# A change to a kernel

A Trainium2 kernel in raw Bass. Each change is traced through the code before it is run; then its result is given, and at the end why.

## The inputs

From the reference program:

~~~python
D_MODEL = 1024
BATCH = 1
SEQ = 128
DEPTH = 1
DEC_BATCH = 1
DEC_SEQ = 1024
PAST_LEN = 128
F32 = jnp.float32
GRID_W = 64
EPS = 1e-6
NEG = -1e30
M_HEADS = 4
M_WIDTH = D_MODEL // 2
M_DH = M_WIDTH // M_HEADS
M_CHUNK = 64
A_HEADS = 8
A_KV = 2
A_REP = A_HEADS // A_KV
A_DH = (D_MODEL // 2) // A_HEADS
WINDOW = 128
BLOCK = 128
ROPE_BASE = 10000.0
IN_SIZES = (M_WIDTH, M_WIDTH, M_WIDTH, M_WIDTH, 4 * M_HEADS, A_HEADS * A_DH, A_KV * A_DH, A_KV * A_DH)
IN_COLS = 4 * M_WIDTH + 4 * M_HEADS + (A_HEADS + 2 * A_KV) * A_DH
N_KEYS = 128
N_EXPERTS = N_KEYS * N_KEYS
P_HEADS = 8
P_DKEY = 256
P_HALF = P_DKEY // 2
P_TOPK = 16
P_TOKBLK = 128
kernel_name = 'hybrid_mlstm_swa_peer_diffusion_step'
_drawn_inputs = setup_inputs
def setup_inputs(seed: int = 0) -> dict:
    key = jax.random.key(seed)
    ks = jax.random.split(key, 28)
    def nrm(k, shape, s=1.0):
        return (s * jax.random.normal(k, shape)).astype(F32)
    gate_base = jnp.tile(jnp.repeat(jnp.array([0.0, 3.0], F32), M_HEADS), 2)
    return {
        'x_prompt': nrm(ks[0], (BATCH, SEQ, D_MODEL)),
        'x_sample': nrm(ks[1], (DEC_BATCH, DEC_SEQ, D_MODEL)),
        'c': nrm(ks[2], (DEC_BATCH, D_MODEL)),
        'cache_attn_k': nrm(ks[3], (DEC_BATCH, DEPTH, PAST_LEN, A_KV, A_DH)),
        'cache_attn_v': nrm(ks[4], (DEC_BATCH, DEPTH, PAST_LEN, A_KV, A_DH)),
        'state_mlstm_C': nrm(ks[5], (DEC_BATCH, DEPTH, 2, M_HEADS, M_DH, M_DH)),
        'state_mlstm_n': nrm(ks[6], (DEC_BATCH, DEPTH, 2, M_HEADS, M_DH)),
        'state_mlstm_m': nrm(ks[7], (DEC_BATCH, DEPTH, 2, M_HEADS)),
        'c_ctx': nrm(ks[8], (D_MODEL,)),
        'w_ada': nrm(ks[9], (DEPTH, D_MODEL, 6 * D_MODEL), D_MODEL ** -0.5),
        'b_ada': nrm(ks[10], (DEPTH, 6 * D_MODEL), 0.01),
        'norm1_g': 1.0 + nrm(ks[11], (DEPTH, D_MODEL), 0.05),
        'norm2_g': 1.0 + nrm(ks[12], (DEPTH, D_MODEL), 0.05),
        'w_in': nrm(ks[13], (DEPTH, D_MODEL, IN_COLS), D_MODEL ** -0.5),
        'b_gates': gate_base + nrm(ks[14], (DEPTH, 4 * M_HEADS), 0.5),
        'mh_norm_g': 1.0 + nrm(ks[15], (DEPTH, M_WIDTH), 0.05),
        'q_norm_g': 1.0 + nrm(ks[16], (DEPTH, A_DH), 0.05),
        'k_norm_g': 1.0 + nrm(ks[17], (DEPTH, A_DH), 0.05),
        'sink_logits': nrm(ks[18], (DEPTH, A_HEADS)),
        'w_out': nrm(ks[19], (DEPTH, D_MODEL, D_MODEL), D_MODEL ** -0.5),
        'peer_w_q': nrm(ks[20], (DEPTH, D_MODEL, P_HEADS * P_DKEY), D_MODEL ** -0.5),
        'peer_sub_a': nrm(ks[21], (DEPTH, N_KEYS, P_HALF), P_HALF ** -0.5),
        'peer_sub_b': nrm(ks[22], (DEPTH, N_KEYS, P_HALF), P_HALF ** -0.5),
        'peer_u': nrm(ks[23], (DEPTH, N_EXPERTS, D_MODEL), D_MODEL ** -0.5),
        'peer_v': nrm(ks[24], (DEPTH, N_EXPERTS, D_MODEL), P_HEADS ** -0.5),
    }
def setup_inputs(seed=0):
    import zlib
    import numpy as np
    out = dict(_drawn_inputs(seed))
    spreads = {}
    factors = {'state_mlstm_C': 5.638,
     'state_mlstm_n': 8.0,
     'state_mlstm_m': 8.0,
     'mh_norm_g': 3.198,
     'q_norm_g': 7.988,
     'sink_logits': 44.354}
    for name, (base, spread) in spreads.items():
        noise = np.random.default_rng([zlib.crc32(name.encode()), seed]).standard_normal(out[name].shape)
        drawn = base * np.exp(spread * noise) if base else spread * noise
        out[name] = __import__('jax').numpy.asarray(drawn.astype(out[name].dtype))
    for name, factor in factors.items():
        out[name] = (out[name] * factor).astype(out[name].dtype)
    return out
~~~

## The kernel

This version passes the check below. Parts that the changes do not touch are left out, as marked.

~~~python
from contextlib import ExitStack
from itertools import chain
import numpy as np
import concourse.bass as bass
from concourse import mybir
ALU = mybir.AluOpType
ACT = mybir.ActivationFunctionType
AX = mybir.AxisListType
F32 = mybir.dt.float32
U32 = mybir.dt.uint32
P = 128
D = 1024
KD = D // P
TILES = 9
COND = 2
MH, MW = 4, 512
AH, AKV, ADH = 8, 2, 64
QKH = AH + AKV
PH, TOPK = 8, 16
SLOTS = PH * TOPK
GROUP = 8
NSIDE = 2 * PH
# ... lines 23 to 29 left out
NC = 2
# ... lines 31 to 36 left out
    def __init__(self, eng, sem, per=0, t=0, tick=None):
# ... lines 38 to 55 left out
def conditioning(nc, g, io):
# ... lines 57 to 59 left out
    with ExitStack() as ctx:
        def sb(name, shape, dt=F32):
            return ctx.enter_context(nc.sbuf_tensor(name, shape, dt))
# ... lines 63 to 81 left out
        with nc.Block() as block:
            @block.sync
            def _(sp):
# ... lines 85 to 88 left out
            def _(act):
# ... lines 90 to 110 left out
            def _(pool):
# ... lines 112 to 119 left out
            def _(pe):
# ... lines 121 to 137 left out
                for i, dst in enumerate((shiftT, scaleT)):
# ... lines 139 to 144 left out
            def _(dve):
# ... lines 146 to 238 left out
def gate_columns(pe, g, dst, d, ti, ends):
    end = P - 1 if d == 0 else 0
    side = slice(32 * d, 32 * d + MH)
    for h in range(MH if ends else 0):
        pe.matmul(dst[:, P + h:P + h + 1], g.sel[side, h, :],
                  g.inter[side, ti * P + end:ti * P + end + 1], start=True, stop=True)
# ... lines 245 to 260 left out
def back_rows(dve, g, c):
# ... lines 262 to 275 left out
    for r in range(2):
        part = slice(32 * r, 32 * r + MH)
        end = P - 1 if r == 0 else 0
        last = dve.tensor_tensor(g.ends[part, r], chunks(g.inter[part, :])[:, :, end].unsqueeze(1).to_broadcast([MH, MH, TILES]),
                                 g.ident[part, part].unsqueeze(2).to_broadcast([MH, MH, TILES]), ALU.mult)
    last.then_inc(g.s_rows, 1)
def project_in(nc, g, io):
# ... lines 283 to 286 left out
    with ExitStack() as ctx:
        def sb(name, shape, dt=F32):
            return ctx.enter_context(nc.sbuf_tensor(name, shape, dt))
# ... lines 290 to 301 left out
        heads = sb("in_heads", [P, QKH * ADH + AKV * ADH + 4 * MH])
# ... lines 303 to 322 left out
        s_xr = sem("in_x_rms_ready")
# ... lines 324 to 330 left out
        s_xn = sem("in_xn_ready")
# ... lines 332 to 356 left out
        with nc.Block() as block:
            @block.sync
            def _(sp):
# ... lines 360 to 433 left out
            def _(pool):
# ... lines 435 to 437 left out
                def normalise(t):
                    pool.wait_ge(s_x, t * 16 + 16)
                    pool.wait_ge(s_xr, t)
                    pool.tensor_tensor(xn[:], xn[:], rms[:, QKH:QKH + 1].to_broadcast([P, D]), ALU.mult).then_inc(s_xn, 1)
                def swap(t):
                    pool.wait_ge(s_normed, t + 1)
                    src = heads[:, 0:QKH * ADH].rearrange("p (h s c) -> p h s c", s=2, c=ADH // 4)
# ... lines 445 to 452 left out
                for d in range(2):
                    pool.tensor_copy(g.rfix[d][:], g.rows[d][:, 0:P]).then_inc(s_xn, 1)
# ... lines 455 to 462 left out
            def _(pe):
                def turn_x(t):
                    pe.wait_ge(s_xn, t)
# ... lines 466 to 474 left out
                def tile(t, par, first=False, last=False):
                    if not first:
                        pe.wait_ge(s_hT0, t)
                        pe.wait_ge(s_hT1, t)
                    for b, (c0, n) in enumerate(((C_A, 512), (C_R, REST), (C_Q, 512), (C_K, 512), (C_V, 512), (C_O, 512))):
                        if first and b != 1:
                            i = max(b - 1, 0)
                            pe.wait_ge(g.s_w_in[i], W_IN_BASE[i] + W_IN_DONE)
                        if b >= 3 or not first:
                            if b < 2:
                                pe.wait_ge(s_za, t * 4 - 2 + b)
                            elif b == 2:
                                pe.wait_ge(s_za, t * 4)
                            elif b < 5:
# ... lines 489 to 491 left out
                        for k in range(KD):
# ... lines 493 to 495 left out
                            if last and k == EACH and b == 3:
                                pe.wait_ge(s_ae, len(PARTS))
                                pe.wait_ge(s_xn, TILES + 1)
# ... lines 499 to 511 left out
                        if b == 4:
                            if not first:
# ... lines 514 to 518 left out
                    if not first:
                        pe.wait_ge(s_aqTe, t)
                        pe.wait_ge(s_attTd, t)
                    for h in range(AH // 2):
                        pe.transpose(aqTp[:, h * P:(h + 1) * P], heads[:, h * P:(h + 1) * P], g.ident[:])
                    mm = pe.transpose(akTp[:, 0:P], heads[:, AH * ADH:QKH * ADH], g.ident[:])
# ... lines 525 to 539 left out
                for t in range(TILES):
                    tile(t, t % 2, first=t == 0, last=t == TILES - 1)
            @block.scalar
            def _(act):
# ... lines 544 to 552 left out
                def tile(t, par, first=False, last=False):
# ... lines 554 to 560 left out
                    if not first:
# ... lines 562 to 572 left out
                    elif not first:
                        gate_logs(act, g, t - 1, s_attTd)
                    if not first:
# ... lines 576 to 584 left out
                    if first:
# ... lines 586 to 613 left out
                for t in range(TILES):
                    tile(t, t % 2, first=t == 0, last=t == TILES - 1)
            @block.vector
            def _(dve):
# ... lines 618 to 629 left out
                def tile(t, par, first=False, seed=False, last=False):
# ... lines 631 to 637 left out
                    if not first:
                        dve.wait_ge(s_attT, t)
                    dve.tensor_copy(heads[:, 0:NQ].rearrange("p (r g d) -> p g r d", g=AKV, d=ADH),
                                    zp[0][:].rearrange("p (g r d) -> p g r d", g=AKV, d=ADH)).then_inc(s_zd, 1)
                    dve.wait_ge(s_z, t * 6 + 2)
                    dve.tensor_copy(heads[:, NQ:NQ + REST], zp[1][:, 0:REST]).then_inc(s_zd, 1)
# ... lines 644 to 646 left out
                    c.link(dve.tensor_tensor(sqh, heads[:, 0:NK], heads[:, 0:NK], ALU.mult))
                    hv = heads[:, 0:NK].rearrange("p (h d) -> p h d", d=ADH)
# ... lines 649 to 653 left out
                    dve.reciprocal(rms[:], rms[:]).then_inc(s_xr, 1)
                    dve.wait_ge(s_xr, t + 1)
                    c.link(dve.tensor_tensor(hv, hv, rms[:, 0:QKH].unsqueeze(2).to_broadcast([P, QKH, ADH]), ALU.mult))
                    if first:
                        dve.wait_ge(s_small, 32)
                        dve.wait_ge(s_gz, 3)
                    dve.tensor_tensor(heads[:, 0:NK], heads[:, 0:NK], g10[:], ALU.mult).then_inc(s_normed, 1)
# ... lines 661 to 666 left out
                    if first:
                        ca.link(dve.tensor_copy(g.new_kv[:], heads[:, NQ:NQ + 2 * AKV * ADH]))
# ... lines 669 to 675 left out
                    dve.tensor_tensor(heads[:, 0:NK], heads[:, 0:NK], turned[:], ALU.add).then_inc(s_rope, 1)
                    dve.wait_ge(s_rope, t + 1)
                    ins = dve.tensor_copy(g.av[:, t + 1, :], heads[:, NK:NK + AKV * ADH])
# ... lines 679 to 693 left out
                    if not first and not last:
# ... lines 695 to 702 left out
                def add_gate_bias(gv):
                    return dve.tensor_tensor(gv, heads[:, (QKH + AKV) * ADH:].rearrange("p (d s r) -> p s d r", d=2, s=2),
# ... lines 705 to 720 left out
                def ada_take(n):
# ... lines 722 to 725 left out
                    elif PARTS[n] == 4:
# ... lines 727 to 735 left out
                for t in range(TILES):
                    tile(t, t % 2, first=t == 0, seed=t == 1, last=t == TILES - 1)
def mix_and_experts(nc, g, io):
    GROUP = 8
    PAIRS = SLOTS // NC
    SUBS = 15
    UNITS = 2 * TILES
    ML = 3 * UNITS
    LEAD = 6
    FIRST = 3
    NG = NSIDE // 4
    TURN = 6
    ROWS = TURN + 11
    PART = TURN + 28
# ... lines 750 to 755 stand in the diff
    FILL = 8
    LOW = -3.0e38
    def tiles(t):
        return (t, 0 if t == 0 else TILES - t)
    def second(t):
        return TURN + 14 if t else LEAD_STEPS - 11
    def parts(t):
# ... lines 763 to 779 stand in the diff
                return half, k - at
        return None, 0
    def due(t, r):
        if t == STREAMED - 1:
            return r < WQ_AT
        return t == 0 and r < SUBS or 17 <= r < 23 or r >= 51 or r % 2
    def pace(t, r):
        if t == STREAMED - 1:
            return int(r < 17 or r >= WQ_AT - 1) + int(r >= 48 and r % 2)
        return 1 + int(t == 0 and r % 8 == 2)
    def buffer_of(m):
        if m < HQ:
            return m % 4
        if m < NSIDE:
            return (0, 1, 4, 5)[m % 4]
# ... lines 795 to 803 left out
    def kv_next(u):
        for v in range(u + 1, UNITS):
# ... lines 806 to 812 left out
    def drive(begin, pair, mixer, route, mlstm):
        cells = mlstm()
        for _ in range(LEAD):
# ... lines 816 to 822 left out
        for k in range(LEAD_STEPS):
            for _ in range(cells_beside(k)):
                next(cells, None)
            next(steps)
        for _ in cells:
            pass
        begin()
        for t in range(TILES):
            left = steps_of(t) - steps_ahead(t) + (PART if t + 1 < TILES else 0)
            for r in range(PAIRS):
                pair(t, r)
                for _ in range(min(pace(t, r), left)):
# ... lines 835 to 838 left out
            for _ in range(left):
                next(steps)
    with ExitStack() as ctx:
        def sb(name, shape, dt=F32, **kw):
            return ctx.enter_context(nc.sbuf_tensor(name, shape, dt, **kw))
# ... lines 844 to 850 left out
        ring = [sb(f"fx_ring{i}", [P, 2 * D]) for i in range(GROUP)]
        h2r1 = [sb(f"fx_h2_1_{i}", [P, D]) for i in range(NC)]
        gate2 = sb("fx_gate2", [P, D])
        h2r = [[sb(f"fx_h2_0_{i}", [P, D]) for i in range(NC)], h2r1]
# ... lines 855 to 866 left out
        x1r = sc[:, 0:NSIDE // 2, :].rearrange("p s k -> p (s k)")
# ... lines 868 to 879 left out
        top = sb("rt_top", [P, PH, TOPK])
        pos = sb("rt_pos", [P, PH, TOPK], U32)
# ... lines 882 to 885 left out
        gsum = sb("rt_gsum", [P, PH])
        gex = sb("rt_gexp", [P, PH, TOPK])
        w_out = g.w_out
        with g.early as early:
            def esb(name, shape, dt=F32):
                return early.enter_context(nc.sbuf_tensor(name, shape, dt, side="right"))
            wq = [esb(f"rt_wq{i}", [P, HALF])[:] for i in range(WQ)] + [x[:] for x in h2r[0]]
# ... lines 893 to 898 left out
            mhg = esb("at_mh_g", [P, KD // 2])
            gate1 = esb("at_gate1", [P, D])
            s = [esb(f"at_s{i}", [P, 4 * P]) for i in range(2)]
            pT = [esb(f"at_pT{i}", [P, 4 * P]) for i in range(2)]
            nmx = esb("at_negmax", [P, AH])
            rs = esb("at_sum", [P, AH])
            mx = esb("at_max", [P, AH])
            es = esb("at_sink_exp", [P, AH])
            hq = esb("at_h_square", [P, MW])
            sg = esb("at_sigmoid", [P, MW])
            hr = esb("at_hrms", [P, MH])
            mix = esb("at_mix", [P, D])
            mixT = esb("at_mixT", [P, KD, P])
            x1 = esb("at_x1", [P, D])
            xn = esb("at_xn", [P, D])
# ... lines 914 to 919 stand in the diff
        qP = [psum(f"rt_qP{i}") for i in range(2)]
        cP = psum("rt_cP", (P, 4, P))
        sT = acc[0][:].rearrange("p (h n) -> p h n", n=P)
        oE = acc[0][:].rearrange("p (h n) -> p h n", n=256)
        R = [x[:].rearrange("p (h n) -> p h n", n=256) for x in (acc[1], qP[0], qP[1])]
        misc = cP[:].rearrange("p h n -> p (h n)")
        qP0, cP0 = ST, aP[:].rearrange("p (h n) -> p h n", n=P)
        s_ldq, s_ldk = g.s_ldq, g.s_ldk
        s_r = sem("ml_rfix_ready")
        s_col = sem("ml_colT_done")
        s_cols = sem("ml_cols_ready")
        s_gk = sem("ml_gk_ready")
        s_e = sem("ml_e_ready")
        s_eb = g.s_w[0:2]
        s_em = sem("ml_e_masked")
# ... lines 935 to 945 left out
        s_so = [sem(f"ml_state_moved{d}") for d in range(2)]
        s_hst = [sem(f"ml_h_stored{d}") for d in range(2)]
# ... lines 948 to 978 left out
        s_xr = sem("rt_x1_in")
# ... lines 980 to 983 left out
        s_xn = sem("rt_xn_ready")
# ... lines 985 to 1004 left out
        s_g = [sem(f"fx_fetched{i}") for i in range(GROUP)]
        s_xi = sem("fx_x1_in")
# ... lines 1007 to 1013 left out
        s_st = sem("fx_stored")
        with nc.Block() as block:
            @block.sync
            def _(sp):
                def load_head(t):
                    if t > 1:
                        sp.wait_ge(s_sc, heads_before(t, 2))
                    elif t:
# ... lines 1022 to 1027 left out
                def load_h(t):
                    if t == 1:
                        for d in range(2):
                            sp.wait_ge(s_hst[d], 16 * (TILES - 1))
# ... lines 1032 to 1046 left out
                def mixer(t):
                    for k in range(SUBS):
# ... lines 1049 to 1052 left out
                        if k == 2 and t:
                            sp.wait_ge(s_x1o, t * 16)
                            sp.wait_ge(s_xn, 1)
                            sp.dma_start(x1[:], io.x[t]).then_inc(s_x, 16)
                        if k == 10 and t + 1 < TILES:
                            load_head(t + 1)
                        if k == 14 and t:
                            store_x1(t)
                        yield
                def store_x1(t):
                    sp.wait_ge(s_x1, t * 2 + 2)
                    sp.dma_start(g.x1_dram[t], x1[:]).then_inc(s_x1o, 16)
                def chunk(m):
                    if m < NSIDE * STREAMED:
                        if before(m) is not None:
                            sp.wait_ge(s_qd, before(m) + 1)
                        k, half = m % KD, m // KD % 2
                        i = buffer_of(m)
                        sp.dma_start(wq[i], io.w_q[k * P:(k + 1) * P, half * HALF:(half + 1) * HALF]
# ... lines 1072 to 1078 stand in the diff
                        if k == 4 and t == 0:
                            store_x1(0)
                            chunk(HQ + 2)
                            chunk(HQ + 3)
                            sp.dma_start(gate1[:], g.gate_dram[1:1 + 1, :].to_broadcast([P, D])).then_inc(s_g1, 16)
                        half, j = query_at(t, k)
                        if half is not None and j < KD:
                            m = t * NSIDE + half * KD + j
                            for later in range(m + 1, m + 7):
                                if before(later) == m:
                                    chunk(later)
                        yield
# ... lines 1091 to 1100 stand in the diff
                    sp.dma_start(gate2[:], g.gate_dram[COND:COND + 1, :].to_broadcast([P, D])).then_inc(s_g2, 16)
                def load_scores(u):
                    t, d = divmod(u, 2)
                    sp.wait_ge(s_qk, u - 1)
                    load_qkT(sp, g, d, tiles(t)[d])
                def load_sums(u):
                    t, d = divmod(u, 2)
                    if u >= 4:
                        sp.wait_ge(s_e, u - 3)
                    load_gate_sums(sp, g, d, tiles(t)[d])
                def load_values(u, after):
                    t, d = divmod(u, 2)
                    sp.wait_ge(s_o, after * 2 + 2)
                    sp.wait_ge(s_cd, after * 2 + 2)
                    if u == 6:
                        sp.wait_ge(s_den, after + 1)
                    load_kv(sp, g, kv_of(u), tiles(t)[d])
                def mlstm():
                    for u in range(UNITS + 1):
# ... lines 1120 to 1123 left out
                        if 0 < u < UNITS - 1:
# ... lines 1125 to 1127 left out
                                load_values(v, u - 1)
                        if u == 4:
                            load_values(6, u - 1)
                        if u == 2:
                            sp.dma_start(gate1[:], g.gate_dram[0:0 + 1, :].to_broadcast([P, D])).then_inc(s_g1, 16)
                        if u in (1, 2):
                            d = u - 1
                            end = P - 1 if d == 0 else 0
                            sp.wait_ge(s_so[d], 16)
                            sp.wait_ge(s_cn, 4 * u)
                            sp.dma_start(io.new_c[d], cs[d]).then_inc(s_so[d], 16)
                            sp.dma_start(io.new_m[d], g.mx[32 * d:32 * d + MH, end:end + 1]).then_inc(s_so[d], 16)
                        if 2 <= u < UNITS - 2:
                            load_sums(u + 2)
                        yield
# ... lines 1143 to 1149 stand in the diff
                        sp.dma_start(gate2[:], g.gate_dram[COND + 1:COND + 1 + 1, :].to_broadcast([P, D])).then_inc(s_g2, 16)
                    if t and r == 12:
                        store_y(t - 1)
                    if t == STREAMED - 1 and r == WQ_AT:
                        sp.wait_ge(s_qd, NSIDE * STREAMED)
                        sp.wait_ge(s_x1o, TILES * 16)
                        for half in range(2):
                            part = slice(half * HALF, (half + 1) * HALF)
                            for k in range(KD):
                                sp.dma_start(w_q[:, k, part], io.w_q[k * P:(k + 1) * P, part]).then_inc(s_wqr[half], 16)
                sp.wait_ge(g.s_kv_out, 16 * TILES)
                sp.wait_ge(g.s_qkT_out, 16 * TILES)
                sp.wait_ge(g.s_aqT_out, 16 * TILES)
                load_head(0)
                for d in range(2):
                    sp.dma_start(c0[d], io.c0[d]).then_inc(s_so[d], 16)
                sp.dma_start(sink[:], io.sink).then_inc(s_small, 16)
                sp.dma_start(mhg[:], io.mh_g[0:1, :].rearrange("o (k p) -> p (o k)", p=P),
                             allow_slow_non_contiguous=True).then_inc(s_small, 16)
# ... lines 1169 to 1179 stand in the diff
            @block.gpsimd
            def _(pool):
                c = Count(pool, s_pool)
                def mixer(t):
                    for k in range(SUBS):
                        if k == 4:
                            if t:
                                pool.wait_ge(s_hl, t * 32)
                                c.link(pool.tensor_tensor(hs, hs, hq[:], ALU.add))
                            else:
                                pool.wait_ge(s_hd, 2)
                                c.link(pool.tensor_tensor(hs, hd[0], hd[1], ALU.add))
                            pool.tensor_tensor(hq[:], hs, hs, ALU.mult).then_inc(s_hs, 1)
                        if k == 8:
                            pool.wait_ge(s_hr, t + 1)
# ... lines 1195 to 1199 left out
                def route(t):
                    for _ in range(steps_of(t)):
                        yield
                def fetch(f):
                    t, i = divmod(f, SLOTS)
                    for part, (first, heads) in enumerate(parts(t)):
                        if i == first * TOPK:
                            pool.wait_ge(s_route, routed(t, part))
                    j = f % GROUP
                    pool.indirect_dma_start(out=ring[j][:], out_offset=None, in_=io.uv,
                                            in_offset=bass.IndirectOffsetOnAxis(ap=eidx[t % 2][:, i:i + 1], axis=0),
                                            ).then_inc(s_g[j], 16)
                def turn_rows(u):
# ... lines 1213 to 1216 left out
                    pool.tensor_copy(g.rfix[d][:], g.rows[d][:, ti * P:ti * P + P]).then_inc(s_r, 1)
                def divided(u):
                    d = u % 2
                    if u >= 4:
                        pool.wait_ge(s_hst[d], 16 * (u // 2 - 1))
                    pool.wait_ge(s_den, u + 1)
                    pool.tensor_tensor(hd[d].rearrange("p (h n) -> p h n", h=MH), num[d][:, :, 0:P],
                                       den[d][:].unsqueeze(2).to_broadcast([P, MH, P]), ALU.mult).then_inc(s_hd, 1)
                def mlstm():
                    turn_rows(2)
                    for u in range(UNITS + 1):
                        t, d = divmod(u, 2)
                        if 2 <= u < UNITS - 1:
                            turn_rows(u + 1)
                        if 2 <= u < UNITS - 2:
                            pool.wait_ge(s_cols, u - 1)
                            i = kv_of(u)
                            pool.wait_ge(s_ldk[i], W_IN_DONE + 16 * kv_loads(u))
                            weighted_keys(pool, g, i, d).then_inc(s_gk, 1)
                        yield
                        if 2 <= u < UNITS:
                            pool.wait_ge(s_e, u - 1)
# ... lines 1239 to 1251 stand in the diff
                        if f + GROUP < TILES * SLOTS:
                            pool.wait_ge(s_acc, f + 1)
                            fetch(f + GROUP)
                pool.iota(iota[:], pattern=[[1, TOPK]], base=0, channel_multiplier=0,
                          allow_small_or_imprecise_dtypes=True).then_inc(s_const, 1)
                drive(begin, pair, mixer, route, mlstm)
            @block.tensor
            def _(pe):
                def mixer(t):
                    def score(h):
                        if h < 2:
                            pe.wait_ge(s_x1, t * 2 - 1 + h)
                        if h >= 2:
                            pe.wait_ge(s_pT, heads_before(t, 2) + (h - 1))
                        grp = h // (AH // AKV)
# ... lines 1267 to 1349 left out
                def route(t):
                    banks = (qP if t else qP0,) * 2
                    qq = banks[0]
                    def query(half, k):
                        m = t * NSIDE + half * KD + k
                        if t < STREAMED:
# ... lines 1356 to 1385 left out
                    def turn_x1():
                        pe.wait_ge(s_xn, t + 1)
# ... lines 1388 to 1418 left out
                def columns(u):
                    t, d = divmod(u, 2)
                    pe.wait_ge(s_r, u - 1)
# ... lines 1422 to 1427 left out
                def mlstm():
                    for u in range(UNITS + 1):
                        if u == UNITS:
# ... lines 1431 to 1438 left out
                        if u:
                            pe.wait_ge(s_cn, min(u, UNITS - 2) * 4)
                        if u == UNITS - 1:
                            pe.wait_ge(s_n, u * 2 - 1)
                        if t == 1:
                            pe.wait_ge(s_so[d], 16)
# ... lines 1445 to 1457 left out
                        if 1 <= u < UNITS - 1:
                            columns(u + 1)
                        yield
                        if t:
                            if u < UNITS - 2:
# ... lines 1463 to 1465 left out
                        for p in range(2):
                            if p and t:
                                pe.wait_ge(s_t, u * 2 - 2)
                            if u < UNITS - 2:
# ... lines 1470 to 1482 left out
                def begin():
                    pe.wait_ge(s_hd, UNITS)
                def pair(t, r):
                    if t and r == 0:
                        pe.wait_ge(s_gated, t * 2)
                    for cg in range(NC):
                        i = r * NC + cg
                        pe.wait_ge(s_diag, t * SLOTS + i + 1)
                        for b in range(2):
                            mm = pe.matmul(acc[b][cg * TOKS:(cg + 1) * TOKS, :], wsel[:, i % (2 * FILL), :],
                                           ring[(t * SLOTS + i) % GROUP][:, D + b * 512:D + (b + 1) * 512],
# ... lines 1494 to 1499 left out
            def _(act):
# ... lines 1501 to 1522 left out
                                               accum_out=rs[:, h:h + 1]).then_inc(s_p, 1)
                        if t and k == 7:
                            act.wait_ge(s_dif, t + 1)
                            act.activation(es[:], es[:], ACT.Exp).then_inc(s_es, 1)
                        if t and k in (2, 4, 6, 8):
                            for h in (k - 2, k - 1):
                                act.wait_ge(s_pTp, heads_before(t, 2) + (h + 1))
                                if (t - 1) * AH + h >= 2:
                                    act.wait_ge(s_pv, heads_before(t, 1) + (h - 1))
                                act.activation(pT[h % 2][:], ST[h % 2][:], ACT.Copy).then_inc(s_pT, 1)
                        if k == 10:
                            act.wait_ge(s_mT, t + 1)
                            act.activation(mixT[:, 4:8, :].rearrange("p k n -> p (k n)"), ST[1][:], ACT.Copy).then_inc(s_mTe, 1)
                        yield
                def route(t):
# ... lines 1538 to 1544 stand in the diff
                            else:
                                act.wait_ge(s_x1, 2)
                            act.activation(qs, x1t, ACT.Square, accum_out=ss[:]).then_inc(s_sq, 1)
                        if k == TURN - 2:
                            act.wait_ge(s_ms, t + 1)
                            act.activation(ss[:], ss[:], ACT.Sqrt).then_inc(s_rt, 1)
                        if k == TURN - 1:
                            act.wait_ge(s_rr, t + 1)
                            act.activation(qs, x1t, ACT.Copy, scale=ss[:]).then_inc(s_xn, 1)
                        if k == TURN:
                            act.wait_ge(s_xT, t + 1)
                            cnd = min(t, 1)
                            for j in range(4, KD):
                                last = act.activation(hq2T[:, j, :], qq[1][:, (j - 4) * P:(j - 3) * P], ACT.Identity,
                                                      bias=g.shift[:, 1, j, cnd:cnd + 1], scale=g.scale[:, 1, j, cnd:cnd + 1])
                            last.then_inc(s_hTe, 1)
                        if ROWS < k <= ROWS + NC:
                            cg = k - ROWS - 1
                            act.wait_ge(s_h2p, t * NC + cg + 1)
                            if t >= 2:
                                act.wait_ge(s_st, (t - 1) * 16)
                            act.activation(h2r[t % 2][cg][:, 512:D], qq[1][:], ACT.Copy).then_inc(s_h2a, 1)
                        half, j = query_at(t, k)
                        if half is not None and j == 8:
                            act.wait_ge(s_qd, t * NSIDE + (half + 1) * KD)
                            for b in range(2):
                                last = act.activation(qs[:, b * 512:(b + 1) * 512], banks[half][b][:], ACT.Copy)
                            last.then_inc(s_qs, 1)
                        if half is not None and j == 9:
                            act.wait_ge(s_qt, t * 2 + half + 1)
                            if t * 2 + half:
                                act.wait_ge(s_c, (t * 2 + half) * 2)
                            for b in range(2):
                                act.activation(qT[b][:].rearrange("p k n -> p (k n)"), banks[half][b][:], ACT.Copy).then_inc(s_qT, 1)
                        for hh, at in enumerate((TURN, second(t))):
                            if at + 10 <= k < at + 12:
                                b = 2 * hh + k - at - 10
# ... lines 1582 to 1588 stand in the diff
                def store_h(u):
                    t, d = divmod(u, 2)
                    if u < 2:
                        return
                    act.wait_ge(s_hd, u + 1)
                    act.dma_start(g.h_dram[d, tiles(t)[d]], hd[d]).then_inc(s_hst[d], 16)
                def exponentials(u):
                    d = u % 2
                    act.wait_ge(s_col, u - 1)
                    act.wait_ge(s_den, u - 1)
                    if u >= 4:
                        act.wait_ge(s_gk, u - 3)
                    last = gate_exponentials(act, g, misc, d, u < FIRST)
                    if u == FIRST:
                        last = act.activation(decay[:].rearrange("p r h t -> p (r h t)"),
# ... lines 1604 to 1609 left out
                def mlstm():
                    for u in range(UNITS + 1):
                        if u == UNITS:
# ... lines 1613 to 1628 left out
                        if 1 <= u < UNITS - 1:
# ... lines 1630 to 1646 left out
            def _(dve):
                ca = Count(dve, s_att)
                cr = Count(dve, s_mid)
                def mixer(t):
# ... lines 1651 to 1659 left out
                    for k in range(SUBS):
# ... lines 1661 to 1711 left out
                        if k in (12, 14):
                            half = k // 2 - 6
                            hc = slice(half * 512, (half + 1) * 512)
# ... lines 1715 to 1718 left out
                            ca.link(dve.tensor_tensor(xn[:, hc], ST[half][:], gate1[:, hc], ALU.mult))
                            dve.tensor_tensor(x1[:, hc], x1[:, hc], xn[:, hc], ALU.add).then_inc(s_x1, 1)
# ... lines 1721 to 1743 left out
                def route(t):
# ... lines 1745 to 1747 left out
                    for k in range(steps_of(t)):
# ... lines 1749 to 1760 left out
                        if ROWS < k <= ROWS + NC:
                            cg = k - ROWS - 1
                            dve.wait_ge(s_h2p, t * NC + cg + 1)
                            if t >= 2:
                                dve.wait_ge(s_st, (t - 1) * 16)
                            dve.tensor_copy(h2r[t % 2][cg][:, 0:512], qq[0][:]).then_inc(s_h2d, 1)
                        next(best, None)
                        yield
                    for _ in best:
                        yield
                def choose(t):
                    c = cr
                    at = 0
                    for i, (first, heads) in enumerate(parts(t)):
# ... lines 1775 to 1783 stand in the diff
                    part = slice(first * TOPK, (first + heads) * TOPK)
                    for b in range(first // 2, (first + heads) // 2):
                        dve.wait_ge(s_cs, t * NG + (b + 1))
                        yield from top16(c, range(4 * b, 4 * b + 4), sc, srest, val, idx)
                    v4 = val[:, lists, :].rearrange("p (h s) k -> p h s k", s=2)
                    c4 = cand[:, hs4, :].rearrange("p h (a b) -> p h a b", a=TOPK)
                    c.link(dve.tensor_tensor(c4, v4[:, :, 0, :].unsqueeze(3).to_broadcast([P, heads, TOPK, TOPK]),
                                             v4[:, :, 1, :].unsqueeze(2).to_broadcast([P, heads, TOPK, TOPK]), ALU.add))
                    yield
                    yield from top16(c, range(first, first + heads), cand, rest, top, pos)
                    dve.tensor_tensor(gex[:, hs4], top[:, hs4], top[:, hs4, 0:1].to_broadcast([P, heads, TOPK]),
                                      ALU.subtract).then_inc(s_gd, 1)
                    posf = pos[:, hs4, :].rearrange("p h k -> p (h k)")
                    c.link(dve.tensor_scalar(psel[:, 0, part], posf, 4, None, ALU.logical_shift_right))
                    c.link(dve.tensor_scalar(psel[:, 1, part], posf, TOPK - 1, None, ALU.bitwise_and))
                    c.link(dve.tensor_copy(pself[:, :, part], psel[:, :, part]))
# ... lines 1800 to 1802 left out
                    used = flat[:, 0:heads * TOPK * TOPK]
                    h3 = used.rearrange("p (q b) -> p q b", b=TOPK)
                    h4 = used.rearrange("p (h a b) -> p h a b", h=heads, b=TOPK)
                    for side in range(2):
                        c.link(dve.tensor_tensor(h3, pself[:, side, part].unsqueeze(2).to_broadcast([P, heads * TOPK, TOPK]),
                                                 iota[:].unsqueeze(1).to_broadcast([P, heads * TOPK, TOPK]), ALU.is_equal))
                        c.link(dve.tensor_tensor(h4, h4, i4[:, :, side, :].unsqueeze(2).to_broadcast([P, heads, TOPK, TOPK]),
                                                 ALU.mult))
                        c.link(dve.tensor_reduce(ab[:, side, part], h3, AX.X, ALU.add))
                        yield
                    pairs = slice(first * TOPK // NC, (first + heads) * TOPK // NC)
                    for cg in range(NC):
                        tok = slice(cg * TOKS, (cg + 1) * TOKS)
                        of = ab[tok, :, part].rearrange("p s (k n) -> p s k n", n=NC)
# ... lines 1817 to 1824 left out
                    for cg in range(NC):
                        tok = slice(cg * TOKS, (cg + 1) * TOKS)
                        of = gex[tok, hs4, :].rearrange("p h (k n) -> p h k n", n=NC)
                        for half in range(NC):
                            to = gates[t % 2][half * TOKS:(half + 1) * TOKS, :].rearrange("p (h k c) -> p h k c", h=PH, c=NC)
                            ins = dve.tensor_tensor(to[:, hs4, :, cg], of[:, :, :, half],
                                                    gsum[tok, hs4].unsqueeze(2).to_broadcast([TOKS, heads, TOPK // NC]), ALU.mult)
# ... lines 1832 to 1834 left out
                def mlstm():
                    cm = Count(dve, s_mlc)
                    for u in range(UNITS + 1):
                        if u:
                            finish(u - 1, cm)
                        if u == UNITS:
# ... lines 1841 to 1855 left out
                def finish(u, cm):
# ... lines 1857 to 1859 left out
                    if u in (2, 3):
                        dve.wait_ge(s_so[d], 48)
                    held_c = c0[d] if u in (2, 3) else cs[d]
                    for p in range(2):
                        if u < UNITS - 2:
                            dve.wait_ge(s_cd, u * 2 + (p + 1))
                        for j in range(2 if u < UNITS - 2 else 0):
# ... lines 1867 to 1878 left out
                            dve.tensor_tensor(nv, nv, (R[0], oE)[p][:, :, 0:C1], ALU.add).then_inc(s_n, 1)
                    dve.wait_ge(s_n, u * 2 + 2)
                    if u >= 2:
                        dve.wait_ge(s_hd, u - 1)
                    cm.link(dve.scalar_tensor_tensor(den[d][:], num[d][:, :, P], -1.0, num[d][:, :, P], ALU.mult, ALU.max))
                    cm.link(dve.tensor_tensor(den[d][:], den[d][:], cols[d][:, 2, :], ALU.max))
                    dve.reciprocal(den[d][:], den[d][:]).then_inc(s_den, 1)
                def begin():
                    for d in range(2):
                        dve.wait_ge(s_hst[d], 16 * (TILES - 1))
                    dve.tensor_reduce(pick[:], g.ident[:].rearrange("p (s t) -> p t s", s=NC), AX.X, ALU.add).then_inc(s_const, 1)
                    dve.wait_ge(s_const, 2)
                def close(t):
                    dve.wait_ge(s_acc, (t + 1) * SLOTS)
                    dve.wait_ge(s_g2, 16 + 16 * min(t, 1))
# ... lines 1894 to 1913 stand in the diff
                    if r == 0:
                        dve.wait_ge(s_h2a, (t + 1) * NC)
                        dve.wait_ge(s_h2d, (t + 1) * NC)
                    if (r * NC) % FILL == 0:
                        lo = (r * NC) % (2 * FILL)
                        if n * NC >= 2 * FILL:
                            dve.wait_ge(s_acc, n * NC - FILL)
                        dve.tensor_tensor(wsel[:, lo:lo + FILL, :], pick[:].unsqueeze(1).to_broadcast([P, FILL, TOKS]),
                                          gates[t % 2][:, r * NC:r * NC + FILL].unsqueeze(2).to_broadcast([P, FILL, TOKS]),
                                          ALU.mult).then_inc(s_fill, 1)
                    for cg in range(NC):
                        i = r * NC + cg
                        j = (t * SLOTS + i) % GROUP
                        col = i % (2 * FILL)
                        dve.wait_ge(s_g[j], 16 * ((t * SLOTS + i) // GROUP + 1))
                        dve.tensor_tensor_reduce(out=ring[j][:, 0:D], in0=ring[j][:, 0:D], in1=h2r[t % 2][cg][:],
# ... lines 1930 to 1938 left out
def program(nc, tensors):
    ctx = ExitStack()
    io = Names()
    io.x = tensors["x"]
    io.cond_cols = tensors["cond_cols"]
    io.w_ada = tensors["w_ada"]
    io.b_ada = tensors["b_ada"]
    io.norm_cols = tensors["norm_cols"]
    io.w_in = tensors["w_in"]
    io.b_gates = tensors["b_gates"]
    io.head_norm = tensors["head_norm"]
    io.trig = tensors["trig"]
    io.m0 = tensors["m0"]
    io.c0 = tensors["c0"]
    io.cache_kT = tensors["cache_kT"]
    io.cache_v = tensors["cache_v"]
    io.att_mask = tensors["att_mask"]
    io.sink = tensors["sink"]
    io.mh_g = tensors["mh_g"]
    io.w_out = tensors["w_out"]
    io.w_q = tensors["w_q"]
    io.subT = tensors["subT"]
    io.uv = tensors["uv"]
    io.y = tensors["y"]
    io.new_kv = tensors["new_kv"]
    io.new_c = tensors["new_c"]
    io.new_m = tensors["new_m"]
    with ctx:
        def sb(name, shape, dt=F32):
            return ctx.enter_context(nc.sbuf_tensor(name, shape, dt))
# ... lines 1969 to 1976 left out
        g.s_x = ctx.enter_context(nc.semaphore("in_x_in"))
        uses = ("gate_sums", "gate_sums", "w_in_then_w_q", "w_in_then_w_q")
        g.s_w = [ctx.enter_context(nc.semaphore(f"ada_w_then_{use}_in{j}")) for j, use in enumerate(uses)]
# ... lines 1980 to 1997 left out
        g.x1_dram = dram("x1_scratch", (TILES, P, D))
        with ExitStack() as mixers:
# ... lines 2000 to 2003 left out
            with ExitStack() as state:
# ... lines 2005 to 2015 left out
                g.w_out = g.early.enter_context(nc.sbuf_tensor("w_in_qk_then_w_out", [P, KD, D], F32, side="right"))
                with ExitStack() as weights:
                    g.w_in = weights.enter_context(nc.sbuf_tensor("w_in", [P, KD, IN_COLS - C_V], F32, side="right"))
                    g.xn = weights.enter_context(nc.sbuf_tensor("in_xn", [P, D], F32, side="right"))
                    g.hT0 = weights.enter_context(nc.sbuf_tensor("in_hT0", [P, KD, P], F32, side="right"))
                    conditioning(nc, g, io)
                    g.new_kv = weights.enter_context(nc.sbuf_tensor("new_kv", [P, 2 * AKV * ADH], F32, side="right"))
# ... lines 2023 to 2109 left out
~~~

## The check

Each version is built for the chip and then run in the instruction-level simulator with its race detector on. The run must end, and the outputs must be finite and agree with the reference within bounds. A version can fail by a data race, a semaphore race, a deadlock, NaN or inf, wrong values, a read of memory that it has not written, or a refusal by the build. The simulator fills memory that was never written with NaN and refuses most reads of bytes that still belong to an earlier tile.

## Change 1, to the kernel above

~~~diff
--- before.py
+++ after.py
@@ -750,6 +750,7 @@
     LEAD_STEPS = TURN + 24
     HQ = NSIDE // 2
     WQ_AT = 30
+    IN_GATE_ROOM = 4
     WQ = 2
     STREAMED = 3
     HALF = NSIDE // 2 * P
@@ -763,17 +764,19 @@
         return ((0, 2), (2, 2), (4, 4)) if t == 0 else ((0, 4), (4, 4))
     def routed(t, i):
         return i + 1 + (t * 2 + 1 if t else 0)
-    def pieces(heads):
-        return 9 + 2 * heads
+    def pace_of_ranking(t, i):
+        return 2 if t == 0 and i == 0 else 1
+    def pieces(t, i):
+        return -(-(9 + 2 * parts(t)[i][1]) // pace_of_ranking(t, i))
     def picks(t, i):
         if i == 0:
             return TURN + 11
-        after = picks(t, i - 1) + pieces(parts(t)[i - 1][1])
+        after = picks(t, i - 1) + pieces(t, i - 1)
         return max(after, second(t) + 11) if parts(t)[i][0] == PH // 2 else after
     def steps_ahead(t):
         return PART if t else LEAD_STEPS
     def steps_of(t):
-        return picks(t, len(parts(t)) - 1) + pieces(PH // 2)
+        return picks(t, len(parts(t)) - 1) + pieces(t, len(parts(t)) - 1)
     def query_at(t, k):
         for half, at in enumerate((TURN, second(t))):
             if at <= k < at + 11:
@@ -914,6 +917,11 @@
         wq += [mix[:], mixT[:].rearrange("p k n -> p (k n)")]
         hs = mix[:, 0:MW]
         w_q = sb("rt_w_q", [P, KD, 2 * D], side="right")
+        x1_kept = [sb(f"fx_x1_kept{i}", [P, D], side="right") for i in range(2)]
+        def kept_on_chip(t):
+            return t >= STREAMED
+        def x1_of(t):
+            return x1_kept[t % 2] if kept_on_chip(t) else h2r[t % 2][0]
         acc = [psum(f"fx_acc{i}") for i in range(2)]
         ST = [psum(f"at_sP{i}") for i in range(2)]
         aP = psum("at_aP")
@@ -1072,7 +1080,11 @@
                                      ).then_inc(s_wq[i], 16)
                 def route(t):
                     for k in range(steps_of(t)):
-                        if k == 0 and t:
+                        if k == 0 and t and kept_on_chip(t):
+                            if kept_on_chip(t - 2):
+                                sp.wait_ge(s_st, (t - 1) * 16)
+                            sp.dma_start(x1_of(t)[:], g.x1_dram[t]).then_inc(s_xr, 16)
+                        elif k == 0 and t:
                             sp.wait_ge(s_route, routed(t, 0) - 1)
                             sp.wait_ge(s_x1o, t * 16 + 16)
                             sp.dma_start(x1r, g.x1_dram[t]).then_inc(s_xr, 16)
@@ -1091,10 +1103,10 @@
                 def load_x1(t):
                     sp.wait_ge(s_dot, (t + 1) * SLOTS)
                     sp.wait_ge(s_x1o, t * 16 + 16)
-                    sp.dma_start(h2r[t % 2][0][:], g.x1_dram[t]).then_inc(s_xi, 16)
+                    sp.dma_start(x1_of(t)[:], g.x1_dram[t]).then_inc(s_xi, 16)
                 def store_y(t):
                     sp.wait_ge(s_out, t + 1)
-                    sp.dma_start(io.y[t], h2r[t % 2][0][:]).then_inc(s_st, 16)
+                    sp.dma_start(io.y[t], x1_of(t)[:]).then_inc(s_st, 16)
                 def begin():
                     for d in range(2):
                         sp.wait_ge(s_hst[d], 16 * (TILES - 1))
@@ -1143,7 +1155,7 @@
                         yield
                         yield
                 def pair(t, r):
-                    if t and r == 2:
+                    if t and r == 2 and not kept_on_chip(t - 1):
                         load_x1(t - 1)
                     if t == 1 and r == 4:
                         sp.wait_ge(s_gated, 2)
@@ -1169,11 +1181,10 @@
                 load_h(0)
                 sp.dma_start(x1[:], io.x[0]).then_inc(s_x, 16)
                 drive(begin, pair, mixer, route, mlstm)
-                load_x1(TILES - 1)
                 for b in range(2):
                     hc = slice(b * 512, (b + 1) * 512)
                     sp.wait_ge(s_out, TILES + b)
-                    sp.dma_start(io.y[TILES - 1][:, hc], h2r[(TILES - 1) % 2][0][:, hc]).then_inc(s_st, 16)
+                    sp.dma_start(io.y[TILES - 1][:, hc], x1_of(TILES - 1)[:, hc]).then_inc(s_st, 16)
                 for d in range(2):
                     sp.wait_ge(s_so[d], 48)
                 sp.wait_ge(s_st, TILES * 16 + 16)
@@ -1239,13 +1250,19 @@
                             causal(pool, g, d).then_inc(s_em, 1)
                         if u:
                             divided(u - 1)
-                        yield
-                        yield
+                        if u == UNITS - 1:
+                            fetch_in_gate_room()
+                        yield
+                        yield
+                def fetch_in_gate_room():
+                    pool.wait_ge(s_r, UNITS - 2)
+                    for d in range(2):
+                        pool.wait_ge(s_so[d], 48)
+                    for f in range(IN_GATE_ROOM):
+                        fetch(f)
                 def begin():
                     pool.wait_ge(s_hd, UNITS)
-                    for d in range(2):
-                        pool.wait_ge(s_hst[d], 16 * (TILES - 1))
-                    for f in range(GROUP):
+                    for f in range(IN_GATE_ROOM, GROUP):
                         fetch(f)
                 def pair(t, r):
                     for f in range((t * PAIRS + r) * NC, (t * PAIRS + r + 1) * NC):
@@ -1538,7 +1555,7 @@
                     banks = (qP if t else qP0,) * 2
                     qq = banks[0]
                     for k in range(steps_of(t)):
-                        x1t = x1r if t else x1[:]
+                        x1t = x1_of(t)[:] if kept_on_chip(t) else x1r if t else x1[:]
                         if k == TURN - 3:
                             if t:
                                 act.wait_ge(s_xr, t * 16)
@@ -1582,7 +1599,7 @@
                                 act.wait_ge(s_c, t * NG + (b + 1))
                                 act.activation(sc[:, 4 * b:4 * b + 4, :], cP[:] if t else cP0, ACT.Copy).then_inc(s_cs, 1)
                         for i, (first, heads) in enumerate(parts(t)):
-                            if k == picks(t, i) + pieces(heads) - 3:
+                            if k == picks(t, i) + pieces(t, i) - (2 if pace_of_ranking(t, i) == 2 else 3):
                                 act.wait_ge(s_gd, routed(t, i))
                                 act.activation(gex[:, first:first + heads], gex[:, first:first + heads], ACT.Exp).then_inc(s_ge, 1)
                         yield
@@ -1775,9 +1792,10 @@
                         while at < picks(t, i):
                             at += 1
                             yield
-                        for _ in chosen(c, t, i, first, heads):
-                            at += 1
-                            yield
+                        for piece, _ in enumerate(chosen(c, t, i, first, heads), 1):
+                            if piece % pace_of_ranking(t, i) == 0 or piece == 9 + 2 * heads:
+                                at += 1
+                                yield
                 def chosen(c, t, i, first, heads):
                     hs4 = slice(first, first + heads)
                     lists = slice(2 * first, 2 * (first + heads))
@@ -1894,20 +1912,26 @@
                     for b in range(2):
                         hc = slice(b * 512, (b + 1) * 512)
                         dve.tensor_tensor(h2r[t % 2][1][:, hc], acc[b][:], gate2[:, hc], ALU.mult).then_inc(s_gated, 1)
+                def x1_loaded(t):
+                    if kept_on_chip(t):
+                        dve.wait_ge(s_xr, t * 16)
+                        dve.wait_ge(s_xn, t + 1)
+                    else:
+                        dve.wait_ge(s_xi, t * 16 + 16)
                 def add_x1(t):
                     dve.wait_ge(s_gated, t * 2 + 2)
-                    dve.wait_ge(s_xi, t * 16 + 16)
-                    xo = h2r[t % 2][0]
+                    x1_loaded(t)
+                    xo = x1_of(t)
                     dve.tensor_tensor(xo[:], xo[:], h2r[t % 2][1][:], ALU.add).then_inc(s_out, 1)
                     dve.wait_ge(s_out, t + 1)
                 def finish_tile(t):
-                    xo, part = h2r[t % 2]
+                    xo, part = x1_of(t), h2r[t % 2][1]
                     for b in range(2):
                         hc = slice(b * 512, (b + 1) * 512)
                         dve.wait_ge(s_acc, (t + 1) * SLOTS + b)
                         dve.tensor_tensor(part[:, hc], acc[b][:], gate2[:, hc], ALU.mult).then_inc(s_gated, 1)
                         dve.wait_ge(s_gated, t * 2 + 1 + b)
-                        dve.wait_ge(s_xi, t * 16 + 16)
+                        x1_loaded(t)
                         dve.tensor_tensor(xo[:, hc], xo[:, hc], part[:, hc], ALU.add).then_inc(s_out, 1)
                 def pair(t, r):
                     n = t * PAIRS + r
~~~

### Trace

**1. Hunks in order.**
- Constants: `IN_GATE_ROOM = 4`.
- `pieces(t, i)` halves, rounding up, for t=0, i=0. This moves `picks` and `steps_of`.
- Allocation: `x1_kept` is two [P, D] tiles (8 KiB per partition), `side="right"`, placed after `w_q`. `kept_on_chip(t)` is t >= 3.
- sp `route`: for t >= 3, x1 goes to `x1_of(t)` with only an `s_st` wait, from t=5. The `s_route` and `s_x1o` waits are gone.
- sp `load_x1`, `store_y` and the tail use `x1_of`, and in `pair` the late load is only for t < 3.
- pool: fetches 0..3 move into `mlstm` at u=17. `begin` drops the `s_hst` waits and fetches 4..7.
- act: x1 source and exp step change. DVE: ranking is paced, and `x1_loaded` uses `s_xr` and `s_xn`.

**2. Ranking counts.** Tile 0, part 0 has 9+4=13 pieces, so 7 slots. Picks are 17, 24 and max(37, 19+11)=37, so `steps_of(0)`=54. Tile 0 then has 54-30+34=58 steps left, and `pace` offers 64+8=72. Other tiles keep picks 17 and 34 and total 51. In `choose`, pieces 2, 4, ..., 12 and 13 yield, which is 7 slots and matches. Score waits are `s_cs` 1 and 2, and act makes those at k=16 and 17, before picks 17 and 24. This closes.

**3. Exp position.** The old offset was 13-3=10, which holds piece 11. The new offset is 7-2=5, and slot 5 holds pieces 11 and 12. `s_gd` precedes it in DVE order. The DVE wait on `s_ge` is left out, but act's step is the same one that holds piece 11. No cycle shows.

**4. Early fetches.** `fetch(0)` waits for `s_route` >= 1, made near k=23 or 24 of `route(0)`. Could DVE or act first need pool work that stands behind it? At u=17, `divided(16)` precedes the call, so `s_hd`=17. `finish(17)` needs only 16. Only `divided(17)` stands behind, and `store_h(17)` on act needs it. Whether act reaches that before the exp at k=22 depends on `cells_beside`, left out. Cell 52 of 57 holds the early fetch and the u=18 cells come last, so no cycle is shown. `s_r` >= 16 counts `turn_rows(2)` to `turn_rows(17)`, exactly 16. `s_so` reaches 16+16+16=48. Both are reachable.

**5. Pool `begin`.** It still waits for `s_hd` 18 but not for the DMAs that read `hd[d]`, counted by `s_hst`. Does any of ring 4..7 share bytes with `hd`? The definition of `hd` is left out, so this stays open and nothing rests on it.

**6. RAW on `x1_dram[t]`.** The new branch has no `s_x1o` wait. Is the store of tile 3 known to have landed? Mixer(8) at k=2 runs `sp.wait_ge(s_x1o, t * 16)`, 128, covering stores 0..7. Mixer steps by tile:
- tile 0: 15+6+13+15=49;
- tile 1: 6+13+22=41;
- tile 2: 30.

The sum is 120=8*15. Mixer(8) therefore has k=0 at tile 2, r=15, k=2 at r=17 and k=14 at r=29. `route(3)` k=0: tile 2 has 17 remaining steps of `route(2)`, taken at r=0..16. `pace` then gives 0 until r=29, so `route(3)` k=0 is at r=29, after that wait. From `route(4)` on, the r=30 wait for `TILES * 16` has passed. The DRAM read closes.

**7. Bytes under `x1_kept`.** `with g.early as early:` ends before `w_q` is allocated, as the dedented lines show. Right-side tiles after it therefore reuse the early room. `w_q` takes 8*2048*4=65536 bytes. Next come `x1_kept[0]` at 64 to 68 KiB from the shared right base and `x1_kept[1]` at 68 to 72.

The early room in printed order holds `w_out` 32 KiB, two `rt_wq` tiles 8, gate1 4, `s` 4, `pT` 4, hq and sg 4, mix 4, mixT 4, x1 4 and xn 4. That is 72 KiB plus small tiles and the hidden ones. Both kept tiles therefore lie on early tiles. With no hidden tile, 68 to 72 KiB is essentially xn with the tail of x1; each hidden KiB moves the range toward x1, mixT, mix, sg and hq. The exact neighbour is left out, but for moderate hidden sizes it is a tile that mixer(8) uses.

**8. First load into that room.** Tile 3 uses `x1_kept[1]`. Its load is `sp.dma_start(x1_of(t)[:], g.x1_dram[t])` at tile 2, r=29. `kept_on_chip(1)` is false, so there is no `s_st` wait. Has mixer(8) finished with the room? Its k=14 step is also at r=29. On sp that is `store_x1(8)`, with `s_x1` >= 18 and then a DMA out of `x1`. In `drive` the printed `for _ in range(min(pace(t, r), left))` stands after `pair`; the mixer step's place is in the left-out lines after it.

If the route step is first, sp has not waited for `s_x1` 18. Its last printed wait on mixer progress is the k=2 one, meaning only tile 7's store has landed. DVE's `dve.tensor_tensor(xn[:, hc], ST[half][:], gate1[:, hc], ALU.mult)` style writes at k=12 and 14, the x1 adds, and earlier uses of mix and mixT are then unordered with the DMA.

If the mixer step is first, `s_x1` 18 orders the DVE writes, but the DMA out of `x1` is still in flight. The Trainium skill's DMA page says two DMAs through one engine or queue are not ordered; only the completion semaphore orders them. That case races only if the room touches `x1`.

**9. Does another wait cover it?** The streamed `w_q` loads use the same freed room and are guarded by `sp.wait_ge(s_qd, NSIDE * STREAMED)` and `sp.wait_ge(s_x1o, TILES * 16)`, but at r=30, one pair later. sp's `pair` waits in tile 2 before that are at r=2 (`s_dot` 256, `s_x1o` 32) and r=12 (`s_out` 2), both before mixer(8) begins at r=15. None covers mixer(8). The suspicion stands.

**10. Later kept tiles.** `route(4)` is past the r=30 wait. For t=5, k=0 is at tile 4, r=17, after `store_y(3)` at r=12, and `s_st` >= 64 means stores 0..3 are done. `x1_loaded(3)` waits for `s_xr` 48 and `s_xn` 4, so load and act's read are both finished. `s_xi` gets 16, 32 and 48 for tiles 0..2, as `add_x1` needs. The tail writes each half after `s_out` 9 and 10. These close.

**11. Weighing.** The counts, early waits and later reuse hold. The load of tile 3's x1 enters room still belonging to mixer(8), with the guarding `s_x1o` 144 wait one pair too late. The detector should report a write to SBUF that nothing orders against mixer(8)'s accesses. The unordered `hd` stores are a second, weaker candidate of the same kind. The forecast is a data race.

Verdict before the run: it fails with a data race (chance of passing: 17 in 100).

### Result

The version failed with a data race.

~~~text
RaceCondition: Single-core race (core 0)
WRITE(fx_x1_kept1) without proper synchronization with prior op WRITE(at_x1) that updates in_x_in to 288, but this WRITE only waited on in_x_in >= 272. Both are SDMA packets (numbered per (queue, engine) ring, over the whole run, in the order their producers registered them): prior is packets on HWDGE queue of SP (qSPDynamicHW) engines 0,1,2,3,4,5,6,7,8,9,10,11,12,13,14,15 (#295 on engine 0); current is packets on HWDGE queue of SP (qSPDynamicHW) engines 0,1,2,3,4,5,6,7,8,9,10,11,12,13,14,15 (#296 on engine 0): same ring (engine 0), but no packet from #295 up to (not including) #296 carries DM [cut]
Prior Instruction I-2717 :  SP DMACopy wait:S[rt_xn_ready]>=1 out=[dt.float32@at_x1_set:[[1024, 128], [1, 1024]]] in=[dt.float32@arg_x_set+1048576:[[1024, 128], [1, 1024]]] queue=qSPDynamicHW mode=Copy oob_is_err=True cce_op=AluOpType.bypass single_packet=False ant_dge_precooked=True  update:S[in_x_in]+=16
Current Instruction I-2718 :  SP DMACopy out=[dt.float32@fx_x1_kept1_set:[[1024, 128], [1, 1024]]] in=[dt.float32@x1_scratch_set+393216:[[1024, 128], [1, 1024]]] queue=qSPDynamicHW mode=Copy oob_is_err=True cce_op=AluOpType.bypass single_packet=False ant_dge_precooked=True  update:S[rt_x1_in]+=16
~~~

## Trying a fix

Step 8 found it: I-2718 loads `fx_x1_kept1` straight after mixer(8)'s `at_x1` load, I-2717, with 272 of 288 awaited. The repair needs `s_x1o` 144 first; SP issues that store later, so the load moves to k=1, after `pair`'s r=30 wait.

~~~diff
--- before.py
+++ after.py
@@ -1081,9 +1081,10 @@
                 def route(t):
                     for k in range(steps_of(t)):
-                        if k == 0 and t and kept_on_chip(t):
+                        if k == 1 and kept_on_chip(t):
+                            sp.wait_ge(s_x1o, TILES * 16)
                             if kept_on_chip(t - 2):
                                 sp.wait_ge(s_st, (t - 1) * 16)
                             sp.dma_start(x1_of(t)[:], g.x1_dram[t]).then_inc(s_xr, 16)
-                        elif k == 0 and t:
+                        elif k == 0 and t and not kept_on_chip(t):
                             sp.wait_ge(s_route, routed(t, 0) - 1)
                             sp.wait_ge(s_x1o, t * 16 + 16)
~~~

At tile 2, r=30 the store of tile 8 is already issued, so `s_x1o` 144 can arrive; it orders the x1 load, the DVE adds and the store before the kept load. Act first needs that load at k=3, so no cycle is seen. Counts of `s_xr` stay the same. Later kept tiles wait on `s_st` as before. The open points are a hidden neighbour in the early room and the later tiles, which the first failure did not reach. Chance of passing: 84 in 100.

The patched version passed the check.

The patched version passes the same check; it was not run on a chip. The patch cures the fault: the load of tile 3 follows the completed store out of `x1`. That mixer(8)'s adds wait for the load into `x1` rests on left-out lines; the passing run bears it out. Of the later kept tiles only 5 to 8 wait on `s_st`; tile 4 is the first to use `x1_kept[0]` and needs no such wait. It gives up one route step of lead for tiles 3 to 8, where only tile 3 was reported. The added wait repeats the r=30 wait for the same count.

## Why change 1 failed

The deciding rule comes from the Trainium skill's DMA page: a DMA's write is not ordered after an earlier DMA's write on the same queue, so a wait must cover the earlier DMA's completion. In the printed code before the change, only the early tiles' own accesses wrote these bytes in the streamed part: `route` loaded x1 into `x1r`, and the one printed tile in the freed room was `w_q`, whose loads stand behind the r=30 waits.

A chip could be harmed too: either load may land last, and mixer(8)'s later adds can write `x1` over the kept data or read it.

The trace in hindsight. The forecast was right. Step 8 decided it, with the byte sum of step 7; the recounts of steps 6 and 9 hold.

Step 8 left two orders open because the mixer's place in `drive` is left out; the adjacent ids settle it as the kept load before `store_x1(8)`. It named the DVE writes and the store out of `x1`, but not the reported prior access, the k=2 load into `x1`. Its mixer-first branch also states the queue rule too broadly: within one ring a later packet's write does come after an earlier packet's read, so the store out of `x1` would be exposed only where the two DMAs' packets for the same bytes run on different engines. Step 7 left the overlapped tile open; the message names `at_x1`.

Step 5's doubt about `hd` was not reported. The patched version keeps those lines and passes the simulator, which settles nothing about a chip. Step 4 rested partly on the unseen `cells_beside`; the patched version shows no deadlock there.

To carry over. When a new tile is allocated in room freed from earlier tiles, find the last DMA and engine access to those earlier tiles in the real interleaving, and check that the first write into the new tile is ordered after them. One queue does not order a write after an earlier write; within one ring a later packet's write does come after an earlier packet's read, and a ring by itself orders nothing across engines.
